# A change to a kernel

A Trainium2 kernel in raw Bass. Each change is traced through the code before it is run; then its result is given, and at the end why.

## The inputs

From the reference program:

~~~python
D_MODEL = 1024
BATCH = 1
SEQ = 256
DEPTH = 1
RWKV_HEADS = 8
RWKV_HEAD_DIM = 64
RWKV_WIDTH = RWKV_HEADS * RWKV_HEAD_DIM
DECAY_LORA = 64
ICLR_LORA = 64
GN_EPS = 64e-5
ATT_HEADS = 8
ATT_HEAD_DIM = 64
ATT_WIDTH = ATT_HEADS * ATT_HEAD_DIM
KV_LATENT = 128
IDX_HEADS = 8
IDX_HEAD_DIM = 64
TOPK_MAX = 256
Q_BLOCK = 128
NUM_BUCKETS = 32
MAX_DISTANCE = 128
NORM_EPS = 1e-6
COL_SIZES = (RWKV_WIDTH, RWKV_WIDTH, RWKV_WIDTH, DECAY_LORA, ICLR_LORA, RWKV_WIDTH,
             ATT_WIDTH, KV_LATENT, ATT_WIDTH, IDX_HEADS * IDX_HEAD_DIM, IDX_HEAD_DIM, IDX_HEADS,
             D_MODEL, D_MODEL)
N_SHIFT = 3 * RWKV_WIDTH + DECAY_LORA + ICLR_LORA
N_IN = sum(COL_SIZES)
CHUNK = 64
HG_HEADS = 8
HG_DK = 128
HG_DV = D_MODEL // HG_HEADS
HG_KW = HG_HEADS * HG_DK
HG_VW = HG_HEADS * HG_DV
FOX_HEADS = 8
FOX_DH = 128
FOX_W = FOX_HEADS * FOX_DH
MEM_LEN = 256
MEM_HEADS = 4
MEM_DH = D_MODEL // MEM_HEADS
D_FF = 2816
N_BRANCH = 2
EPS = 1e-6
IN_COLS = sum(IN_SPLITS)
def setup_inputs(seed=0):
    out = dict(first_inputs(seed))
    for name, value in second_inputs(seed + 1).items():
        if name != "x":
            out[name + "_2"] = value
    return out
def setup_inputs(seed=0):
    import zlib
    import numpy as np
    out = dict(_drawn_inputs(seed))
    spreads = {}
    factors = {'ada_b': 3.415,
     'norm_g': 3.047,
     'w2': 6.171,
     'k_k': 37.719,
     'k_a': 4.816,
     'lnx_g': 21.274,
     'lnx_b': 46.533,
     'kv_norm_g': 8.0,
     'rel_bias': 4.063,
     'b_gate_2': 8.0,
     'ffn2_pre_g_2': 3.097,
     'ffn2_post_g_2': 4.234}
    for name, (base, spread) in spreads.items():
        noise = np.random.default_rng([zlib.crc32(name.encode()), seed]).standard_normal(out[name].shape)
        drawn = base * np.exp(spread * noise) if base else spread * noise
        out[name] = __import__('jax').numpy.asarray(drawn.astype(out[name].dtype))
    for name, factor in factors.items():
        out[name] = (out[name] * factor).astype(out[name].dtype)
    return out
~~~

## The kernel

This version passes the check below. Parts that the changes do not touch are left out, as marked.

~~~python
import math
from contextlib import ExitStack
import numpy as np
import concourse.bass as bass
from concourse import mybir
F32 = mybir.dt.float32
F32R = mybir.dt.float32r
U32 = mybir.dt.uint32
ALU = mybir.AluOpType
ACT = mybir.ActivationFunctionType
AX = mybir.AxisListType
P = 128
NRAW, NHL = 4, 3
# ... lines 14 to 16 left out
for _n, _w in [("c", 8), ("norm_g", 8), ("ada_b", 24), ("shift_mu", 13), ("w0", 4), ("a0", 4), ("k_k", 4),
# ... lines 18 to 20 left out
    VEC[_n] = (sum(w for _, w in VEC.values()), _w)
NVEC = sum(w for _, w in VEC.values())
CON = {}
for _n, _w in [("ident", 128), ("flip", 128), ("strict", 128), ("incl", 128), ("zero", 128), ("causal", 128),
               ("ones64", 128), ("off", 7 * 128), ("reset", 256), ("one", 256), ("eps", 4), ("hot", 384)]:
    CON[_n] = (sum(w for _, w in CON.values()), _w)
NCON = sum(w for _, w in CON.values())
def constants():
# ... lines 29 to 41 left out
    put("reset", np.broadcast_to(np.arange(256) % P != 0, (P, 256)))
    put("one", np.ones((P, 256)))
    put("eps", np.broadcast_to(np.array([1e-6, 64e-5, 4e-6, 0.0]), (P, 4)))
# ... lines 45 to 52 left out
class Engine:
# ... lines 54 to 63 left out
    def wait(self, *waits):
        for w in waits:
            for sem, v in (w if isinstance(w, list) else [w]):
                if v > self.seen.get(sem.name, 0):
# ... lines 68 to 81 left out
class Loader:
    def __init__(self):
        self.q, self.count = Engine(None, False), {}
    def __call__(self, out, in_, sem, *waits):
        self.q.wait(*waits)
        self.q.ops.append((lambda e: e.dma_start(out, in_), (sem, 16)))
        self.count[sem.name] = self.count.get(sem.name, 0) + 16
        return (sem, self.count[sem.name])
def program(nc, I, consts, vecs, out):
    ctx = ExitStack()
    with ctx:
# ... lines 93 to 102 left out
        V, A, G, T = (Engine(sem(n), s) for n, s in
                      [("s_vec", True), ("s_act", True), ("s_pool", True), ("s_pe", False)])
# ... lines 105 to 107 left out
        s_row = sem("s_row")
# ... lines 109 to 119 left out
        row = glob("row", [P, 1024])
        st = glob("st", [P, 16])
        PS = [ctx.enter_context(nc.psum_tensor(f"ps{i}", [P, 512], F32)) for i in range(8)]
        free = [[] for _ in range(8)]
        turn = {"main": 0, "side": 0}
        BANKS = {"main": [0, 1, 2, 3], "side": [4, 5, 6, 7]}
# ... lines 126 to 143 left out
        def tt(E, o, a, b, op, *w):
            return E(lambda e: e.tensor_tensor(o, a, b, op), *w)
        def ts(E, o, a, s1, s2, op0, op1, *w):
            if op1 is None:
                return E(lambda e: e.tensor_scalar(o, a, s1, None, op0), *w)
            return E(lambda e: e.tensor_scalar(o, a, s1, s2, op0, op1), *w)
        def stt(o, a, s, b, op0, op1, *w):
            return V(lambda e: e.scalar_tensor_tensor(out=o, in0=a, scalar=s, in1=b, op0=op0, op1=op1), *w)
        def act(o, a, f, *w, **kw):
            return A(lambda e: e.activation(o, a, f, **kw), *w)
        def cp(E, o, a, *w):
            if E is A:
                return act(o, a, ACT.Copy, *w)
            return E(lambda e: e.tensor_copy(o, a), *w)
        def mm(o, l, r, start, stop, *w, inc=False, skip=False):
            return T(lambda e: e.matmul(o, l, r, start=start, stop=stop, skip_group_check=skip), *w, inc=inc)
        def mm3(o, l, r, start, stop, *w, inc=False):
            mm(o, l[0], r[0], start, False, *w)
            mm(o, l[0], r[1], False, False)
            return mm(o, l[1], r[0], False, stop, inc=inc)
        def tr(o, a, *w, inc=False):
            return T(lambda e: e.transpose(o, a, ident), *w, inc=inc)
        def split(hi, lo, a, *w):
            t = cp(A, hi, a, *w)
            return tt(V, lo, a, hi, ALU.subtract, t)
        tasks, slabs = [], []
# ... lines 170 to 191 stand in the diff
                while left:
                    for g in list(left):
                        try:
                            next(g)
                        except StopIteration:
                            left.remove(g)
# ... lines 198 to 218 left out
        def prefetch():
            while ring["fetched"] < len(slabs):
                i = ring["fetched"]
                parts, shape, _ = slabs[i]
                old, w = i - NRAW, []
                if old >= 0:
                    if (use_tok if slabs[old][2] else lo_tok).get(old) is None:
# ... lines 226 to 232 left out
        def split_ahead(upto):
            while ring["split"] < min(upto, len(slabs)):
                i = ring["split"]
                if not slabs[i][2]:
                    c = len(place)
                    before = [j for j in place if place[j] == c - NHL]
                    if i >= ring["fetched"] or (before and before[0] not in use_tok):
# ... lines 240 to 243 left out
                    hi_tok[i] = cp(A, h[:, 0:n], r[:, 0:n], dma_tok[i], *[use_tok[j] for j in before])
                    lo_tok[i] = tt(G, l[:, 0:n], r[:, 0:n], h[:, 0:n], ALU.subtract, hi_tok[i])
# ... lines 246 to 261 left out
        def run_tasks():
            prefetch()
            for t in tasks:
                for _ in t() or ():
                    advance()
        def rms_rows(src, n, col, junk, *w, eps=0):
# ... lines 268 to 271 left out
            return V(lambda e: e.reciprocal(r, r), a)
        class Ready:
            def __init__(self, hi, lo):
                self.p, self.tok = (hi, lo), [[] for _ in range(hi.shape[1])]
        h_ = Ready(*hT)
        def norm(xn, tmp, src, g, *w, dst=h_, bias=None, scale=None, scaled=True):
            scale = scale or (lambda f: vcol(g, f))
            def rstd(t, junk):
# ... lines 280 to 282 left out
                return V(lambda e: e.reciprocal(r, r), a)
            v = list(w)
            if scaled:
                for t in range(2):
                    rstd(t, xn[:, t, :])
                    v = ts(V, xn[:, t, :], src[:, t, :], st[:, t:t + 1], None, ALU.mult, None)
# ... lines 289 to 292 left out
            for f0 in range(0, 8, 2):
                b = bank("side")
                for t in range(2):
                    for f in (f0, f0 + 1):
                        k = tr(PS[b][:, (f - f0) * 256 + t * 128:(f - f0) * 256 + t * 128 + 128],
                               src_[:, t, f * 128:f * 128 + 128], free[b], v, inc=True)
                if bias is None:
                    for f in (f0, f0 + 1):
                        a = act(dst.p[0][:, f, :], PS[b][:, (f - f0) * 256:(f - f0) * 256 + 256], ACT.Copy, k, scale=scale(f))
                for f in (f0, f0 + 1):
                    i = PS[b][:, (f - f0) * 256:(f - f0) * 256 + 256]
                    hi, lo = dst.p[0][:, f, :], dst.p[1][:, f, :]
                    if bias is None:
                        q = stt(lo, i, scale(f), hi, ALU.mult, ALU.subtract, a)
                    else:
                        o = tmp[:, f - f0, :]
                        q = ts(V, o, i, scale(f), bias(f), ALU.mult, ALU.add, k)
                        a = cp(A, hi, o, q)
                        q = tt(V, lo, o, hi, ALU.subtract, a)
                    dst.tok[f] = [a, q]
# ... lines 313 to 317 left out
        def run(gen):
            for _ in gen:
                pass
        row_free = [[]]
        def load_row(name):
# ... lines 323 to 325 left out
            row_tok[0] = load(row[:, :], a.rearrange("(a n) -> a n", a=1).broadcast_to([P, 1024]), s_row, *row_free[0])
        row_tok = [None]
        def post_evac(y, yg, t, n, p, m):
            c = slice(n * 512, n * 512 + 512)
            v = cp(V, y[:, t, c], p, m)
            tt(G, yg[:, t, c], y[:, t, c], row[:, c], ALU.mult, row_tok[0], v)
            return act(p, p, ACT.Square, v, accum_out=st[:, 8 + 2 * t + n:9 + 2 * t + n])
        def post(yg, t, half):
# ... lines 334 to 338 left out
            V(lambda e: e.reciprocal(r, r), a)
            row_free[0] = [g]
# ... lines 341 to 344 left out
        def tm_out(key, lhs, kh, evac, kind="main"):
# ... lines 346 to 349 left out
            for t in range(2):
                for k in range(2):
                    kk = 2 * kh + k
                    l = [z[:, kk, t * 128:t * 128 + 128] for z in lhs.p]
                    m = mm3(PS[bs[t]][:, :], l, (hi[:, k, :], lo[:, k, :]), kk == 0, kk == 7,
                            *(free[bs[t]] if kk == 0 else []), lhs.tok[kk], inc=(k == 1))
# ... lines 356 to 361 left out
        def fm_tiles(n, rhs, evac, nk=8, kind="main", hold=False):
            per = 8 // nk
            for j0 in range(0, n, 2):
                b = bank(kind)
                w = min(2, n - j0)
                for j in range(j0, j0 + w):
                    if j % per == 0:
                        held[0] = take()
                    hi, lo = held[0]
                    c0 = (j % per) * 128
                    for k in range(nk):
                        m = mm3(PS[b][:, (j - j0) * 256:(j - j0) * 256 + 256], (hi[:, k, c0:c0 + 128], lo[:, k, c0:c0 + 128]),
                                (rhs.p[0][:, k, :], rhs.p[1][:, k, :]), k == 0, k == nk - 1, free[b], rhs.tok[k],
                                inc=(k == nk - 1))
                        if k % 2 == 1 and not (k == nk - 1 and (j == j0 + w - 1 or (j + 1) % per == 0)):
                            yield
                    if ((j + 1) % per == 0 or j == n - 1) and not (hold and j == n - 1):
# ... lines 379 to 383 left out
        def attention(bufs, heads, logits, mask, vt, nkt, outp):
            z, pt, red = bufs
            pt_free = []
            for g in range(0, len(heads), 4):
                for t in range(2):
                    n = 128 * nkt[t]
                    for h0 in range(0, 4, 2):
                        b = bank("side")
# ... lines 392 to 396 left out
                        if m is None:
                            v = cp(V, z[t][:, h0:h0 + 2, :], i, k, pt_free)
                        else:
                            v = tt(V, z[t][:, h0:h0 + 2, :], i, m.unsqueeze(1).broadcast_to([P, 2, n]), ALU.add, k, pt_free)
                        free[b] = [v]
                        yield
                    mx, sm, rc = (red[:, t, q, :] for q in range(3))
                    zt = z[t]
                    v = V(lambda e, mx=mx, zt=zt: e.tensor_reduce(mx, zt[:, :, :], AX.X, ALU.max, negate=True))
                    for h in range(4):
                        a = act(zt[:, h, :], zt[:, h, :], ACT.Exp, v, bias=red[:, t, 0, h:h + 1],
# ... lines 408 to 414 stand in the diff
                        for j in range(nh):
                            for k in range(nkt[t]):
                                m = tr(PS[b][:, (j * nkt[t] + k) * 128:(j * nkt[t] + k) * 128 + 128],
                                       zt[:, h0 + j, k * 128:k * 128 + 128], v, free[b], inc=True)
                        o = pt[:, h0:h0 + nh, 0:nkt[t], t * 128:t * 128 + 128]
                        i = PS[b][:, :].rearrange("p (j k q) -> p j k q", j=nh, k=nkt[t])
                        c = cp(V, o, i, m, pt_free)
                        free[b] = [c]
                    yield
                for j in range(4):
                    h = heads[g + j]
                    b = bank("side")
                    if nkt[0] == 2:
                        mm(PS[b][:, 0:256], vt(h, 0), pt[:, j, 0, :], True, False, c, free[b])
                        m = mm(PS[b][:, 0:256], vt(h, 1), pt[:, j, 1, :], False, True, inc=True)
                    else:
                        mm(PS[b][:, 0:256], vt(h, 0), pt[:, j, 0, :], True, False, c, free[b])
                        m = mm(PS[b][:, 128:256], vt(h, 1), pt[:, j, 1, 128:256], False, True, inc=True)
# ... lines 433 to 468 left out
        def load_small():
# ... lines 470 to 473 left out
            load(kvg[:, :], I["kv_norm_g"].broadcast_to([P, 128]), s_misc)
            load(hot[:, :], consts[0:32, NC:NC + 384], s_misc)
            small["t"] = load(relb[:, :], I["rel_bias"], s_misc)
        def distance_bias():
            b = bank("side")
            m = mm(PS[b][0:8, 0:384], relb[:, :], hot[:, :], True, True, small["t"], free[b], inc=True)
            q = cp(V, biasv[:, :], PS[b][0:8, 0:384], m)
# ... lines 481 to 496 left out
        S = M1
# ... lines 498 to 503 left out
        def ada_cols(j):
            z = j % 2
            o = acc[:, z, :]
            for kh in range(2):
                w = take()
                for k in range(4):
                    if kh + k == 0:
                        v = ts(V, o, w[:, 0, :], cs[:, 0:1], None, ALU.mult, None, acc_free[z])
# ... lines 512 to 519 left out
            for f in range(2):
                m = mm(o[:, f:f + 1], acc[:, z, f * 128:f * 128 + 128], ones1[:, :], True, True, v, w, inc=True)
            acc_free[z] = row_free[0] = [m]
# ... lines 523 to 532 left out
        for j in range(8):
# ... lines 534 to 537 left out
            if j in (3, 5):
                do(lambda: next(first["n"]))
# ... lines 540 to 546 left out
        R = {}
        def open_rwkv():
# ... lines 549 to 556 left out
            for n in ("bt", "kt", "bonus"):
# ... lines 558 to 562 left out
            for n in ("c", "lw", "a", "kkn"):
# ... lines 564 to 568 left out
        def shifted(t0):
            def evac(j0, p, m):
# ... lines 571 to 573 left out
                a = cp(A, u, p, m, R.get(("u", z), []))
                tt(V, d[:, :, 1:256], u[:, :, 0:255], u[:, :, 1:256], ALU.subtract, a)
                v = ts(V, d[:, :, 0:1], u[:, :, 0:1], -1.0, None, ALU.mult, None)
# ... lines 577 to 580 left out
                R["tok"] = v
# ... lines 582 to 588 left out
        def rwkv():
            r, k, v_, wa = R["rkv"][:, 0:4, :], R["rkv"][:, 4:8, :], R["rkv"][:, 8:12, :], R["rkv"][:, 12, :]
            AR, bt, kt, c, lw, a, kkn = (R[n] for n in ("AR", "bt", "kt", "c", "lw", "a", "kkn"))
            sq = kt
            t = act(wa[0:64, :], wa[0:64, :], ACT.Tanh, R["tok"])
            for dst, p0, cb in ((lw, 0, "w0"), (a, 64, "a0")):
                for f in range(0, 4, 2):
                    b = bank("side")
                    for j in range(2):
                        m = mm(PS[b][:, j * 256:j * 256 + 256], w2a2[p0:p0 + 64, (f + j) * 128:(f + j) * 128 + 128],
                               wa[p0:p0 + 64, :], True, True, t, small["t"], free[b], inc=True)
# ... lines 600 to 606 stand in the diff
                ts(V, kkn[:, f, :], k[:, f, :], vcol("k_k", f), None, ALU.mult, None)
            for f in range(0, 4, 2):
                b = bank("side")
                for j in range(2):
                    m = mm(PS[b][:, j * 256:j * 256 + 256], C("ones64"), sq[:, f + j, :], True, True, s, free[b], inc=True)
                n = act(bt[:, f:f + 2, :], PS[b][:, :].rearrange("p (j t) -> p j t", j=2), ACT.Sqrt, m)
                free[b] = [n]
# ... lines 614 to 627 stand in the diff
            v = tt(V, lw[:, :, :], c[:, :, :], lw[:, :, :], ALU.subtract)
            mid = R["mid"][:, :].rearrange("p (f c) -> p f c", c=2)
# ... lines 630 to 642 stand in the diff
                yield
            sq = kkn
            for f in range(4):
                v = stt(sq[:, f, :], r[:, f, :], vcol("r_k", f), k[:, f, :], ALU.mult, ALU.mult, R["tok"])
            yield
            for f in range(0, 4, 2):
                b = bank("side")
                for j in range(2):
                    m = mm(PS[b][:, j * 256:j * 256 + 256], C("ones64"), sq[:, f + j, :], True, True, v, free[b], inc=True)
# ... lines 652 to 654 left out
            for t in range(2):
                b = bank("side")
                for f in range(4):
                    m2 = tr(PS[b][:, f * 128:f * 128 + 128], v_[:, f, t * 128:t * 128 + 128], v, free[b], inc=True)
                vt_tok = cp(A, R["VT"][:, t, :], PS[b][:, :], m2)
# ... lines 660 to 680 left out
            for g in range(2):
                for src, dst in ((bt, TB), (kt, TK)):
                    for i in range(4):
                        h = 4 * g + i
                        p0, f = (h % 2) * 64, h // 2
                        b = bank("side")
                        for c_ in range(2):
                            m = mm(PS[b][:, c_ * 256:c_ * 256 + 256], src[p0:p0 + 64, f, c_ * 128:c_ * 128 + 128],
                                   AR[p0:p0 + 64, f, c_, :, :].rearrange("p a t -> p (a t)"), True, True, v, free[b], inc=True)
                        o = dst[:, 2 * i:2 * i + 2, :, :].rearrange("p c a t -> p c (a t)")
                        q = V(lambda e, o=o, b=b: e.copy_predicated(
# ... lines 692 to 698 stand in the diff
                def halves(buf, l, c):
                    return buf.rearrange("p n (a c b) -> p (n a) c b", c=2, b=1 << l)[:, :, c, :]
                def half(buf, n, l, c):
                    return buf[:, n, :].rearrange("p (a c b) -> p a c b", c=2, b=1 << l)[:, :, c, :]
                def out(b, n, l):
# ... lines 704 to 709 left out
                w_tok = None
                for q4 in range(2):
                    b = bank("side")
                    for j in range(4):
                        m = mm(PS[b][:, j * 128:j * 128 + 128], OF[:, 4 * q4 + j, :], ident, True, True, o_tok, free[b], inc=True)
                    w_tok = tt(V, W[:, 4 * q4:4 * q4 + 4, :], PS[b][:, :].rearrange("p (j t) -> p j t", j=4),
# ... lines 716 to 722 stand in the diff
                        m = mm(out(b, n, l), OF[:, n, :], half(W, n, l, 0), True, True, o_tok, w_tok, free[b], inc=True)
                    x_tok = cp(A, halves(X1, l, 0), all_out(b, l), m, z_tok)
                    free[b] = [x_tok]
                    if l < 6:
                        o_tok = tt(V, OF, TT, off(l + 1), ALU.mult, m)
                    yield
                    if l < 6:
                        b2 = bank("side")
                        for n in range(NM):
                            m2 = mm(out(b2, n, l), WT[:, n, :], half(X1, n, l, 0), True, True, x_tok, wt_tok, free[b2], inc=True)
                    b = bank("side")
                    for n in range(NM):
                        m = mm(out(b, n, l), X1[:, n, :], half(WT, n, l, 1), True, True, x_tok, wt_tok, free[b], inc=True)
                    if l < 6:
                        zc = X1.rearrange("p n (a c d b) -> p (n a) c d b", c=2, d=2, b=1 << l)[:, :, 1, 0, :]
                        z_tok = G(lambda e, zc=zc: e.memset(zc, 0.0), m)
                        ws = halves(W, l, 0)
                        w_tok = tt(V, ws, ws, all_out(b2, l), ALU.add, m2)
                        free[b2] = [w_tok]
# ... lines 742 to 748 stand in the diff
                    for s_, src in enumerate((bt, kt)):
                        m = tr(PS[b][:, (2 * s_ + j) * 128:(2 * s_ + j) * 128 + 128], src[:, 2 * g + j, 0:128], free[b], inc=True)
                bt_tok = cp(A, btT[:, :, :, :].rearrange("p s j k -> p (s j k)"), PS[b][:, :], m)
                free[b] = [bt_tok]
                s_tok = []
                for c_ in range(2):
                    bb = [bank("side"), bank("side")]
                    for i in range(4):
                        h = 4 * g + i
                        p0, f = (h % 2) * 64, h // 2
                        b = bb[i % 2]
                        o = PS[b][:, (i // 2) * 64:(i // 2) * 64 + 64]
                        m = mm(o, TK[:, 2 * i + c_, 0, :], VT[:, c_, h * 64:h * 64 + 64], True, c_ == 0, free[b], vt_tok, wt_tok, inc=True)
                        if c_ == 1:
                            m = mm(o, AR[p0:p0 + 64, f, 1, 0, :], S0[p0:p0 + 64, f - 2 * g, :], False, True, s_tok, inc=True)
                    for z, b in enumerate(bb):
                        q = cp(V, XU[:, 0, z:4:2, :], PS[b][:, 0:128].rearrange("p (i v) -> p i v", i=2), m)
                        free[b] = [q]
                    yield
                    b = bank("side")
                    for i in range(4):
                        m = mm(PS[b][:, i * 64:i * 64 + 64], WT[:, 2 * i + c_, :], XU[:, 0, i, :], True, True, q, wt_tok, free[b], inc=True)
                    q = cp(V, XU[:, 1, :, :], PS[b][:, 0:256].rearrange("p (i v) -> p i v", i=4), m)
                    free[b] = [q]
                    yield
                    bb = [bank("side"), bank("side")]
                    for i in range(4):
                        h = 4 * g + i
                        p0, f = (h % 2) * 64, h // 2
                        b = bb[i % 2]
                        o = PS[b][:, (i // 2) * 64:(i // 2) * 64 + 64]
                        mm(o, TB[:, 2 * i + c_, 1, :], XU[:, 1, i, :], True, False, q, free[b])
                        m = mm(o, TK[:, 2 * i + c_, 1, :], VT[:, c_, h * 64:h * 64 + 64], False, c_ == 0, inc=True)
                        if c_ == 1:
                            m = mm(o, AR[p0:p0 + 64, f, 1, 1, :], S0[p0:p0 + 64, f - 2 * g, :], False, True, inc=True)
                    for z, b in enumerate(bb):
                        y_tok = cp(A, Y[:, c_, 4 * g + z:4 * g + 4:2, :], PS[b][:, 0:128].rearrange("p (i v) -> p i v", i=2), m)
                        free[b] = [y_tok]
                    if c_ == 0:
                        b = bank("side")
                        for j in range(2):
                            o = PS[b][:, j * 128:j * 128 + 128]
                            mm(o, btT[:, 0, j, :], XU[:, 1, 2 * j:2 * j + 2, :].rearrange("p i v -> p (i v)"), True, False, bt_tok, free[b])
                            m = mm(o, btT[:, 1, j, :], VT[:, 0, (4 * g + 2 * j) * 64:(4 * g + 2 * j + 2) * 64], False, True, inc=True)
                        for j in range(2):
                            for p0 in (0, 64):
                                q = ts(V, S0[p0:p0 + 64, j, :], PS[b][p0:p0 + 64, j * 128 + p0:j * 128 + p0 + 64],
# ... lines 796 to 804 left out
            ts(V, mu[:, 0, :], mu[:, 0, :], 1.0 / 64, None, ALU.mult, None)
            v = tt(V, yv, yv, mu[:, 0, :].unsqueeze(2).broadcast_to([P, 16, 64]), ALU.subtract)
# ... lines 807 to 809 left out
            V(lambda e: e.reciprocal(mu[:, 1, :], mu[:, 1, :]), q)
            v = tt(V, yv, yv, mu[:, 1, :].unsqueeze(2).broadcast_to([P, 16, 64]), ALU.mult)
# ... lines 812 to 814 left out
            for f in range(0, 4, 2):
                b = bank("side")
# ... lines 817 to 832 left out
        def copy_fm(dst, t0):
            return lambda j0, p, m: cp(V, dst[:, t0 + j0:t0 + j0 + p.shape[1], :], p, m)
# ... lines 835 to 842 left out
        def ki_cols():
            def evac(j0, p, m):
                cp(V, kiT[64:128, :], p[64:128, 0, :], m)
                return cp(V, kiT[0:64, :], p[0:64, 1, :])
# ... lines 847 to 854 left out
            free[b] = [cp(V, wi[:, :, :], PS[b][:, 0:16].rearrange("p (t h) -> p t h", t=2), m)]
        def ckv_cols():
# ... lines 857 to 865 left out
            free[b] = [cp(V, lat[:, :, :], PS[b][:, 0:256].rearrange("p (t c) -> p t c", t=2), m)]
            yield
        def dsa():
            qabs, rl, top = DSA["qabs"], DSA["rl"], DSA["top"]
            hk, sc, wk = ([DSA[f"{n}{t}"] for t in range(2)] for n in ("hk", "sc", "wk"))
            olT = row[:, 512:1024].rearrange("p (z t) -> p z t", z=2)
            v = rms_rows(lat, 128, 4, rl[:, 0, 0, 0:128], R["dsa in"])
            for t in range(2):
                v = stt(lat[:, t, :], lat[:, t, :], st[:, 4 + t:5 + t], kvg[:, :], ALU.mult, ALU.mult, small["t"])
            b = bank("side")
            for t in range(2):
# ... lines 877 to 883 stand in the diff
                    p0 = (h % 2) * 64
                    m = mm(PS[b][:, j * 256:j * 256 + 256], wukT[p0:p0 + 64, h // 2 + j, :], qT[p0:p0 + 64, h // 2 + j, :],
                           True, True, R["dsa in"], free[b], inc=True)
                qa_tok = act(qabs[:, h:h + 3:2, :], PS[b][:, :].rearrange("p (j t) -> p j t", j=2), ACT.Copy, m, scale=0.125)
                free[b] = [qa_tok]
            yield
            rl_free = [[], []]
            for t in range(2):
                n = 128 * (t + 1)
                for h in (0, 1, 4, 5):
                    b = bank("side")
                    z = h % 2
                    for j in range(2):
                        p0 = z * 64
                        m = mm(PS[b][:, j * n:j * n + n], qiT[p0:p0 + 64, h // 2 + j, t * 128:t * 128 + 128],
# ... lines 899 to 902 left out
                    for j in range(2):
                        if h + j == 0:
                            v = ts(V, sc[t][:, :], r[:, 0, :], wi[:, t, 0:1], None, ALU.mult, None, a)
                        else:
                            v = stt(sc[t][:, :], r[:, j, :], wi[:, t, h + 2 * j:h + 2 * j + 1], sc[t][:, :], ALU.mult, ALU.add, a)
                    rl_free[z] = [v]
                    yield
                s, w = sc[t], wk[t]
                tt(V, s[:, n - 128:n], s[:, n - 128:n], C("causal"), ALU.add)
                for i in range(8):
# ... lines 913 to 920 stand in the diff
                yield
            def logits(h, t, o):
                n = 128 * (t + 1)
                mm(o, qabs[:, h, t * 128:t * 128 + 128], latT[:, 0:n], True, False, lat_tok, qa_tok, DSA["t_hk"])
                return mm(o, C("flip"), hk[t][:, h, :], False, True, inc=True)
            ol_free = [[], []]
            def outp(h, p, m):
                a = cp(A, olT[:, h % 2, :], p, m, ol_free[h % 2])
                b = bank("side")
                p0 = (h % 2) * 64
                k = mm(PS[b][p0:p0 + 64, 0:256], wuv[:, h * 64:h * 64 + 64], olT[:, h % 2, :], True, True, a, free[b], inc=True)
                ol_free[h % 2] = [k]
                y = zb[p0:p0 + 64, h // 2, :]
                free[b] = [tt(V, y, PS[b][p0:p0 + 64, 0:256], y, ALU.mult, k)]
                return a
            yield from attention(([DSA["z0"], rl[:, :, :, :].rearrange("p a b k -> p (a b) k")],
                                  qq[:, :, :].rearrange("p (j k) t -> p j k t", k=2), DSA["red"]),
                                 list(range(8)), logits, lambda t: wk[t][:, :], lambda h, kt_: lat[:, kt_, :], (1, 2), outp)
        g_rw = rwkv()
        g_ds = dsa()
# ... lines 941 to 966 left out
        def finish_a():
# ... lines 968 to 976 left out
            YA["a"].tok = [[k, A.last()]] * 4
# ... lines 978 to 989 left out
        def finish_b():
            k = split(YA["b"].p[0][:, :, :], YA["b"].p[1][:, :, :], zb[:, :, :], V.last())
            YA["b"].tok = [[k, A.last()]] * 4
# ... lines 993 to 995 left out
        def br_b(t0):
            def evac(j0, p, m):
# ... lines 998 to 1002 left out
                h_.tok[f] = h_.tok[f + 1] = [q, A.last()]
# ... lines 1004 to 1007 left out
        def wo_evac(t0):
            def evac(j0, p, m):
                z = (t0 // 2) % 2
                for j in range(2):
                    v = ts(V, YA["m"][:, z, j, :], p[:, j, :], gate[:, t0 + j:t0 + j + 1], None, ALU.mult, None, m,
                           YA.get(z, []))
                b = bank("side")
# ... lines 1015 to 1029 left out
        def after_block1():
            v = V.last()
            for t in range(2):
# ... lines 1033 to 1035 left out
                V(lambda e, r=r: e.reciprocal(r, r), a)
                k = stt(x[:, t, :], x[:, t, :], r, row[:, :], ALU.mult, ALU.mult, row_tok[0])
            row_free[0] = [k]
# ... lines 1039 to 1042 left out
        def ffn(tag, w_in_, w_down, pre, post_row):
# ... lines 1044 to 1058 left out
            def turn_over():
# ... lines 1060 to 1063 left out
                b = bank("side")
# ... lines 1065 to 1071 left out
                a = cp(A, hi, p, m)
                free[b] = [tt(V, lo, p, hi, ALU.subtract, a)]
                L["pend"] = None
            for u in range(11):
                def evac(t, p, m, u=u):
                    r = st[:, t:t + 1]
                    a = act(L["sg"][:, t, :], p[:, 0:256], ACT.Silu, m, L["r"], scale=r)
                    v = stt(L["ac"][:, u % 2, t, :], p[:, 256:512], r, L["sg"][:, t, :], ALU.mult, ALU.mult, a,
                            L.get("acfree", []))
# ... lines 1081 to 1083 left out
                def unit(kh, u=u, ev=evac):
                    run(tm_out(f"f{tag}{u}", h_, kh, ev))
# ... lines 1086 to 1090 left out
            def down(kk):
                if kk == 0:
                    turn_over()
                    L["bk"] = [bank("main") for _ in range(4)]
# ... lines 1095 to 1118 left out
        def mix_start():
# ... lines 1120 to 1129 left out
            H = Z["H"] = Scope()
            for n in ("b", "q", "k", "E"):
# ... lines 1132 to 1136 left out
            v = tt(V, lb[:, 0, :], vcol("hg_lb_logits_2", 0, 8), vcol("hg_lb_logits_2", 8, 8), ALU.subtract)
            a = act(lb[:, 0, :], lb[:, 0, :], ACT.Sigmoid, v)
            ts(V, lb[:, 1, :], lb[:, 0, :], -1.0, 1.0, ALU.mult, ALU.add, a)
            cp(V, Z["sel"][:, :, :], con[0:8, CON["ident"][0]:CON["ident"][0] + 8].unsqueeze(2).broadcast_to([8, 8, 128]))
        do(mix_start)
        def f_evac(t0):
            def evac(j0, p, m):
                a = act(Z["k"][:, t0:t0 + 2, :], p, ACT.Sigmoid, m)
                for j in range(2):
                    f = t0 + j
                    v = ts(V, Z["E"][:, f, :], Z["k"][:, f, :], Z["lb"][:, 1, f:f + 1], Z["lb"][:, 0, f:f + 1],
                           ALU.mult, ALU.add, a)
                ts(V, Z["k"][:, t0:t0 + 2, :], Z["E"][:, t0:t0 + 2, :], -1.0, 1.0, ALU.mult, ALU.add)
# ... lines 1150 to 1155 left out
        def tm_copy(key, dst):
            for n in range(2):
                def evac(t, p, m, n=n):
                    return cp(V, dst()[:, t, n * 512:n * 512 + 512], p, m)
                yield n, evac
        def hgrn():
            b_, q_, k_, E = Z["b"], Z["q"], Z["k"], Z["E"]
            H = Z["H"]
            AD = H("AD", [P, 8, 2, 128])
            AX_ = H("AXc", [P, 8, 128])
            a = act(E[:, :, :], E[:, :, :], ACT.Ln, V.last())
            for f in range(8):
# ... lines 1168 to 1178 stand in the diff
                    if l is None:
                        return ap
# ... lines 1181 to 1187 stand in the diff
                            s = slice(t * 128, t * 128 + 128)
                            o = PS[b][:, (2 * j + t) * n:(2 * j + t) * n + n]
                            if l is not None:
                                o = o.rearrange("p (a b) -> p a b", b=B)
                            m = mm(o, lhs[:, f + j, s], odd(rhs[:, f + j, s]), True, True, tok, free[b], inc=True)
                    o = AD[:, f:f + per // 2, :, :].rearrange("p j t n -> p (j t) n")
                    d = PS[b][:, :].rearrange("p (j n) -> p j n", j=per)
                    k = mask.unsqueeze(1).broadcast_to([P, per, 128])
                    if l is not None:
                        o = o.rearrange("p j (a c b) -> p j a c b", c=2, b=B)[:, :, :, 1, :]
                        d = d.rearrange("p j (a b) -> p j a b", b=B)
# ... lines 1199 to 1243 stand in the diff
                yield
            for t in range(2):
                for f in range(0, 8, 4):
                    b = bank("side")
                    for j in range(4):
                        h = f + j
                        o = PS[b][:, j * 128:j * 128 + 128]
                        m = mm(o, AD[:, h, t, :], i_[:, t, h * 128:h * 128 + 128], True, t == 0, c, Z["i done"], free[b], inc=True)
                        if t == 1:
                            m = mm(o, AX_[:, h, :], i_[:, 0, h * 128:h * 128 + 128], False, True, inc=True)
                    v = cp(V, o_[:, t, f * 128:f * 128 + 512], PS[b][:, :], m)
                    free[b] = [v]
                yield
            junk = E[:, 0:4, :].rearrange("p f t -> p (f t)")
            rms_rows(o_, 1024, 6, junk, v)
            for t in range(2):
                v = ts(V, o_[:, t, :], o_[:, t, :], st[:, 6 + t:7 + t], None, ALU.mult, None)
            while not Z.get("ga done"):
                yield
            for f in range(0, 8, 2):
                b = bank("side")
# ... lines 1265 to 1275 left out
        for n, ev in tm_copy("i", lambda: Z["i"]):
            tmslabs(w2, [(2048 + 512 * n, 512)], lambda kh, n=n, ev=ev: tm_out(f"i{n}", h_, kh, ev))
# ... lines 1278 to 1285 left out
        for n, ev in tm_copy("v", lambda: Z["vb"]):
            tmslabs(w2, [(6144 + 512 * n, 512)], lambda kh, n=n, ev=ev: tm_out(f"v{n}", h_, kh, ev))
        def fb_cols():
            def evac(j0, p, m):
# ... lines 1290 to 1293 left out
                act(t1, t1, ACT.Exp, scale=-1.0)
                a = act(t1, t1, ACT.Ln, bias=C("one", 0, 1, rows=8))
                stt(xx, xx, 0.0, t1, ALU.min, ALU.subtract, a)
                V(lambda e: e.tensor_tensor_scan(nc_, C("one", rows=8), xx, 0.0, ALU.mult, ALU.add))
                ts(V, lf[:, 3, :], nc_, -1.0, None, ALU.mult, None)
# ... lines 1299 to 1301 left out
        def fox():
            def logits(h, t, o):
                n = 128 * (t + 1)
                mm(o, Z["qb"][:, h, t * 128:t * 128 + 128], Z["kb"][:, h, 0:n], True, False, Z["fox in"])
                return mm(o, Z["sel"][:, h, :], Z["lf"][:, 3, 0:n], False, True, inc=True)
            def mask(t):
                return C("causal") if t == 0 else con[:, CON["zero"][0]:CON["zero"][0] + 256]
            def outp(h, p, m):
                return cp(V, Z["qb"][:, h, :], p, m)
# ... lines 1311 to 1313 left out
        def tm_view(key, f0=0):
            return Z[key][:, f0:f0 + 8, :].rearrange("p f t -> p (f t)").rearrange("p (t n) -> p t n", t=2)
# ... lines 1316 to 1325 left out
        def end_hgrn():
# ... lines 1327 to 1331 left out
            Z["oa"].tok = [[k, A.last()]] * 8
# ... lines 1333 to 1344 left out
        def split_b():
            k = split(Z["oa"].p[0][:, :, :], Z["oa"].p[1][:, :, :], Z["qb"][:, :, :], V.last(), T.last())
            Z["oa"].tok = [[k, A.last()]] * 8
            Z["mem"] = load(tm_view("kb"), I["mem_2"].rearrange("a (t p) d -> p (a t) d", p=P), s_misc, fence())
        do(split_b)
        def br2b(t0):
            def evac(j0, p, m):
# ... lines 1352 to 1355 left out
                h_.tok[t0] = h_.tok[t0 + 1] = [q, A.last()]
# ... lines 1357 to 1361 left out
        def post_slabs(w, key, lhs, y, yg):
            for n in range(2):
                tmslabs(w, [(512 * n, 512)], lambda kh, n=n: tm_out(
                    f"{key}{n}", lhs(), kh, lambda t, p, m: post_evac(tm_view(y), tm_view(yg), t, n, p, m)))
# ... lines 1366 to 1389 left out
        def mem_attention():
# ... lines 1391 to 1394 left out
            for t in range(2):
                for h0 in (0, 2):
                    b = bank("side")
                    for j in range(2):
                        h = h0 + j
                        for d in range(2):
                            m = mm(PS[b][:, j * 256:j * 256 + 256], Z["qb"][:, 2 * h + d, t * 128:t * 128 + 128],
                                   Z["kb"][:, 2 * h + d, :], d == 0, d == 1, t0, free[b], inc=(d == 1))
                    free[b] = [cp(V, z[t][:, h0:h0 + 2, :], PS[b][:, :].rearrange("p (j k) -> p j k", j=2), m)]
                yield
            for t in range(2):
# ... lines 1406 to 1408 left out
                for h in range(4):
                    a = act(zt[:, h, :], zt[:, h, :], ACT.Exp, v, bias=red[:, t, 0, h:h + 1], accum_out=red[:, t, 1, h:h + 1])
                V(lambda e, rc=rc, sm=sm: e.reciprocal(rc, sm), a)
                v = tt(V, zt[:, :, :], zt[:, :, :], rc.unsqueeze(2).broadcast_to([P, 4, 256]), ALU.mult)
                yield
                for h0 in (0, 2):
                    b = bank("side")
# ... lines 1416 to 1419 left out
                    c = cp(V, pt[:, h0:h0 + 2, :, t * 128:t * 128 + 128],
# ... lines 1421 to 1423 left out
            while not Z.get("v done"):
                yield
            for f in range(0, 8, 2):
                b = bank("side")
                for j in range(2):
                    for k in range(2):
                        m = mm(PS[b][:, j * 256:j * 256 + 256], Z["vb"][:, k, (f + j) * 128:(f + j) * 128 + 128],
# ... lines 1431 to 1433 left out
                a = cp(A, hi, i, m)
                q = tt(V, lo, i, hi, ALU.subtract, a)
                Z["oa"].tok[f] = Z["oa"].tok[f + 1] = [a, q]
# ... lines 1437 to 1440 left out
        for n, ev in tm_copy("mv", lambda: Z["vb"]):
            tmslabs(wkv, [(1024 + 512 * n, 512)], lambda kh, n=n, ev=ev: tm_out(f"mv{n}", Z["oa"], kh, ev))
# ... lines 1443 to 1459 left out
        def _(e):
            load.q.play(e)
        @block.vector
        def _(e):
            V.play(e)
        @block.scalar
        def _(e):
            A.play(e)
        @block.gpsimd
        def _(e):
            G.play(e)
        @block.tensor
        def _(e):
# ... lines 1473 to 1502 left out
~~~

## The check

Each version is built for the chip and then run in the instruction-level simulator with its race detector on. The run must end, and the outputs must be finite and agree with the reference within bounds. A version can fail by a data race, a semaphore race, a deadlock, NaN or inf, wrong values, a read of memory that it has not written, or a refusal by the build. The simulator fills memory that was never written with NaN and refuses most reads of bytes that still belong to an earlier tile.

## Change 1, to the kernel above

~~~diff
--- before.py
+++ after.py
@@ -170,22 +170,16 @@
         def slab(parts, shape, plain=False):
             slabs.append((parts, shape, plain))
         side = []
-        step_turn = [0]
         def beside(*gens):
             def go():
-                side[:] = [[g, 0] for g in gens]
+                before = dict((id(g), n) for g, n in side)
+                side[:] = [[g, before.get(id(g), 0)] for g in gens]
             tasks.append(go)
         def advance():
-            for _ in side:
-                s = side[step_turn[0] % len(side)]
-                step_turn[0] += 1
+            for s in side:
                 s[1] -= 1
                 if s[1] <= 0:
-                    try:
-                        s[1] = next(s[0]) or 1
-                        return
-                    except StopIteration:
-                        s[1] = 0
+                    s[1] = next(s[0], None) or 2
         def finish(*gens):
             def go():
                 left = list(gens)
@@ -408,7 +402,7 @@
                                 accum_out=red[:, t, 1, h:h + 1])
                     V(lambda e, rc=rc, sm=sm: e.reciprocal(rc, sm), a)
                     v = tt(V, zt[:, :, :], zt[:, :, :], rc.unsqueeze(2).broadcast_to([P, 4, n]), ALU.mult)
-                    yield
+                    yield 8
                     for h0 in range(0, 4, 4 // nkt[t]):
                         b = bank("side")
                         nh = 4 // nkt[t]
@@ -600,7 +594,7 @@
                     for j in range(2):
                         q = act(dst[:, f + j, :], PS[b][:, j * 256:j * 256 + 256], ACT.Sigmoid, m, bias=vcol(cb, f + j))
                     free[b] = [q]
-            yield
+                yield 3
             for f in range(4):
                 s = act(sq[:, f, :], k[:, f, :], ACT.Square, scale=vcol("k_k", f))
             for f in range(4):
@@ -614,14 +608,16 @@
             ts(V, lw[:, :, :], lw[:, :, :], -math.exp(-0.5), None, ALU.mult, None, q)
             for f in range(4):
                 V(lambda e, f=f: e.tensor_tensor_scan(c[:, f, :], C("reset"), lw[:, f, :], 0.0, ALU.mult, ALU.add))
-            yield
-            ts(V, bt[:, :, :], bt[:, :, :], 1e-12, None, ALU.max, None, n)
-            V(lambda e: e.reciprocal(bt[:, :, :], bt[:, :, :]))
-            tt(V, kkn[:, :, :], kkn[:, :, :], bt[:, :, :], ALU.mult)
+            yield 4
+            for f in range(4):
+                ts(V, bt[:, f, :], bt[:, f, :], 1e-12, None, ALU.max, None, n)
+                V(lambda e, f=f: e.reciprocal(bt[:, f, :], bt[:, f, :]))
+                tt(V, kkn[:, f, :], kkn[:, f, :], bt[:, f, :], ALU.mult)
+                yield 4
             for f in range(4):
                 ts(V, bt[:, f, :], a[:, f, :], -1.0, vcol("k_a", f), ALU.add, ALU.mult)
             stt(k, bt[:, :, :], 1.0, k, ALU.add, ALU.mult)
-            yield
+            yield 4
             cv = c[:, :, :].rearrange("p f (c t) -> p (f c) t", c=2)
             cp(V, R["mid"][:, :], cv[:, :, 63])
             tt(V, cv, cv, R["mid"][:, :].unsqueeze(2).broadcast_to([P, 8, 128]), ALU.subtract)
@@ -630,13 +626,14 @@
             v = tt(V, R["esc"][:, :], c[:, :, 127], mid[:, :, 1], ALU.add)
             ARv = AR[:, :, :, :, :].rearrange("p f c a t -> p (f c) a t")
             act(R["esc"][:, :], R["esc"][:, :], ACT.Exp, v)
+            yield 4
             a0 = act(ARv[:, :, 0, :], lw[:, :, :].rearrange("p f (c t) -> p (f c) t", c=2), ACT.Exp)
             a1 = act(ARv[:, :, 1, :], cv, ACT.Exp)
             a2 = act(kt[:, :, :], c[:, :, :], ACT.Exp, scale=-1.0)
             tt(V, bt[:, :, :], kkn[:, :, :], a[:, :, :], ALU.mult)
             stt(ARv[:, :, 0, :], ARv[:, :, 0, :], -1.0, kkn[:, :, :].rearrange("p f (c t) -> p (f c) t", c=2),
                 ALU.mult, ALU.mult, a0)
-            yield
+            yield 5
             tt(V, bt[:, :, :], bt[:, :, :], kt[:, :, :], ALU.mult, a2)
             tt(V, kt[:, :, :], kt[:, :, :], k, ALU.mult)
             while not R.get("r and v"):
@@ -692,7 +689,7 @@
                             o, tri.unsqueeze(1).broadcast_to([P, 2, 256]), PS[b][:, :].rearrange("p (c n) -> p c n", c=2)),
                             m, zt, war)
                         free[b] = [q]
-                    yield
+                        yield 2
                 off = lambda l: C("off", 128 * l, 128).unsqueeze(1).broadcast_to([P, NM, 128])
                 idb = ident.unsqueeze(1).broadcast_to([P, NM, 128])
                 TT = TB[:, :, 0, :]
@@ -716,7 +713,7 @@
                                ident.unsqueeze(1).broadcast_to([P, 4, 128]), ALU.add, m)
                     free[b] = [w_tok]
                 o_tok = tt(V, OF, TT, off(1), ALU.mult, m)
-                yield
+                yield 3
                 for l in range(1, 7):
                     b = bank("side")
                     for n in range(NM):
@@ -742,7 +739,7 @@
                     ws = halves(WT, l, 1)
                     wt_tok = tt(V, ws, ws, all_out(b, l), ALU.add, m)
                     free[b] = [wt_tok]
-                    yield
+                    yield 3
                 x_free = [m]
                 b = bank("side")
                 for j in range(2):
@@ -877,7 +874,7 @@
                 m = tr(PS[b][:, t * 128:t * 128 + 128], lat[:, t, :], v, free[b], inc=True)
             lat_tok = cp(V, latT[:, :], PS[b][:, 0:256], m)
             free[b] = [lat_tok]
-            yield
+            yield 2
             for h in (0, 1, 4, 5):
                 b = bank("side")
                 for j in range(2):
@@ -913,8 +910,8 @@
                     src = s if i == 0 else w
                     V(lambda e, src=src: e.max(top[:, :], src[:, :]))
                     V(lambda e, src=src, w=w: e.match_replace(w[:, :], top[:, :], src[:, :], GONE))
-                    if i % 4 == 3:
-                        yield
+                    if i % 2 == 1:
+                        yield 2 + t
                 ts(V, w[:, :], w[:, :], -2.0e38, NEG, ALU.is_ge, ALU.mult)
                 tt(V, w[:, n - 128:n], w[:, n - 128:n], C("causal"), ALU.add)
             while not R.get("za zb"):
@@ -1168,11 +1165,7 @@
                 v = V(lambda e, f=f: e.tensor_tensor_scan(b_[:, f, :], C("reset"), E[:, f, :], 0.0, ALU.mult, ALU.add), a)
             zt = G(lambda e: e.memset(AD[:, :, :, :], 0.0))
             yield
-            bv = b_[:, :, :].rearrange("p f t -> p (f t)")
-            qv = q_[:, :, :].rearrange("p f t -> p (f t)")
-            kv = k_[:, :, :].rearrange("p f t -> p (f t)")
-            ev = E[:, :, :].rearrange("p f t -> p (f t)")
-            def masked(l, lhs, rhs, tok):
+            def masked(l, lhs, rhs, tok, part=range(8)):
                 B = 64 if l is None else 1 << l
                 mask = (ident if l is None else C("off", 128 * l, 128)).bitcast(U32)
                 def odd(ap):
@@ -1181,7 +1174,7 @@
                     return ap.rearrange("p (a c b) -> p a c b", c=2, b=B)[:, :, 1, :]
                 per = 4 if l is None else 8
                 n = 512 // per
-                for f in range(0, 8, per // 2):
+                for f in range(part[0], part[0] + len(part), per // 2):
                     b = bank("side")
                     for j in range(per // 2):
                         for t in range(2):
@@ -1199,45 +1192,45 @@
                         k = odd(mask).unsqueeze(1).broadcast_to([P, per, 64 // B, B])
                     c = V(lambda e, o=o, d=d, k=k: e.copy_predicated(o, k, d), m, zt)
                     free[b] = [c]
-                    if f == 0:
-                        yield m
-                yield m
+                    yield m
             for m in masked(None, k_, q_, V.last()):
                 yield
+            e_free = [m, m]
             for l in range(8):
                 B = 1 << l
-                w = m
-                if l < 7:
-                    pv = bv.rearrange("p (n z) -> p n z", z=2 * B)
-                    pe = ev.rearrange("p (n z) -> p n z", z=2 * B)
-                    n = 1024 // B
-                    ref = pv[:, :, B - 1:B].broadcast_to([P, n, B])
-                    tt(V, pe[:, :, 0:B], ref, pv[:, :, 0:B], ALU.subtract, w)
-                    v = tt(V, pe[:, :, B:2 * B], pv[:, :, B:2 * B], ref, ALU.subtract)
-                    a = act(ev, ev, ACT.Exp, v)
-                else:
-                    v = tt(V, E[:, :, 0:128], b_[:, :, 127:128].broadcast_to([P, 8, 128]), b_[:, :, 0:128], ALU.subtract, w)
-                    pe = E[:, :, :].rearrange("p f (n z) -> p (f n) z", z=256)
-                    act(E[:, :, 128:256], b_[:, :, 128:256], ACT.Exp, w)
-                    a = act(E[:, :, 0:128], E[:, :, 0:128], ACT.Exp, v)
-                    n = 8
-                pk = kv.rearrange("p (n z) -> p n z", z=2 * B)
-                pq = qv.rearrange("p (n z) -> p n z", z=2 * B)
-                tt(V, pe[:, :, 0:B], pe[:, :, 0:B], pk[:, :, 0:B], ALU.mult, a)
-                v = tt(V, pe[:, :, B:2 * B], pe[:, :, B:2 * B], pq[:, :, B:2 * B], ALU.mult)
-                yield
-                if l < 7:
-                    for m in masked(l, E, E, v):
-                        yield
-                else:
-                    for f in range(0, 8, 4):
+                for g in range(2):
+                    f0 = 4 * g
+                    part = lambda z: z[:, f0:f0 + 4, :].rearrange("p f t -> p (f t)")
+                    ev = part(E)
+                    if l < 7:
+                        pv, pe, pk, pq = (part(z).rearrange("p (n z) -> p n z", z=2 * B) for z in (b_, E, k_, q_))
+                        ref = pv[:, :, B - 1:B].broadcast_to([P, 512 // B, B])
+                        tt(V, pe[:, :, 0:B], ref, pv[:, :, 0:B], ALU.subtract, e_free[g])
+                        v = tt(V, pe[:, :, B:2 * B], pv[:, :, B:2 * B], ref, ALU.subtract)
+                        a = act(ev, ev, ACT.Exp, v)
+                    else:
+                        pe, pk, pq = (part(z).rearrange("p (n z) -> p n z", z=256) for z in (E, k_, q_))
+                        e_, bb = E[:, f0:f0 + 4, :], b_[:, f0:f0 + 4, :]
+                        v = tt(V, e_[:, :, 0:128], bb[:, :, 127:128].broadcast_to([P, 4, 128]), bb[:, :, 0:128], ALU.subtract,
+                               e_free[g])
+                        act(e_[:, :, 128:256], bb[:, :, 128:256], ACT.Exp, e_free[g])
+                        a = act(e_[:, :, 0:128], e_[:, :, 0:128], ACT.Exp, v)
+                    yield 3
+                    tt(V, pe[:, :, 0:B], pe[:, :, 0:B], pk[:, :, 0:B], ALU.mult, a)
+                    v = tt(V, pe[:, :, B:2 * B], pe[:, :, B:2 * B], pq[:, :, B:2 * B], ALU.mult)
+                    yield 3
+                    if l < 7:
+                        for m in masked(l, E, E, v, range(f0, f0 + 4)):
+                            e_free[g] = m
+                            yield 1
+                    else:
                         b = bank("side")
                         for j in range(4):
-                            m = mm(PS[b][:, j * 128:j * 128 + 128], E[:, f + j, 0:128], E[:, f + j, 128:256], True, True,
+                            m = mm(PS[b][:, j * 128:j * 128 + 128], E[:, f0 + j, 0:128], E[:, f0 + j, 128:256], True, True,
                                    v, free[b], inc=True)
-                        c = cp(V, AX_[:, f:f + 4, :], PS[b][:, :].rearrange("p (j n) -> p j n", j=4), m)
+                        c = cp(V, AX_[:, f0:f0 + 4, :], PS[b][:, :].rearrange("p (j n) -> p j n", j=4), m)
                         free[b] = [c]
-                    yield
+                        yield
             o_ = b_[:, :, :].rearrange("p f t -> p (f t)").rearrange("p (t n) -> p t n", t=2)
             i_ = Z["i"]
             while not Z.get("i done"):
~~~

### Trace

1. Hunks in order.
- a: `beside` keeps counters; `advance` steps every side generator whose counter reaches 0, and a bare `yield` or an exhausted generator gives 2.
- b: `attention`: `yield 8` after the normalise; touches `zt`, `pt`, side banks.
- c: `rwkv`: the yield moves inside the `f` loop, between the sigmoid banks.
- d: `bt`/`kkn` normalise split per `f` with yields; other yields get counts.
- e: new `yield 4` between the `esc` Exp and `a0`.
- f: `TB`/`TK` yield moves into the `i` loop.
- g: counts on the inversion yields and on the `latT` yield.
- h: `dsa` top-k yields at every odd `i`.
- i: `hgrn`: `bv, qv, kv, ev` removed, `masked` gains `part`, and each level is split into halves `g` of `E`, `b_`, `k_`, `q_`, with `e_free[g]`; `AX_` is filled per half.

2. Hunk a. `next(s[0], None) or 2` covers exhaustion, so a finished generator is polled harmlessly. `while not R.get(...)`: `yield` loops poll every second call. The `finish` loop runs `next(g)` until `StopIteration` and ignores the yielded numbers, so every generator completes. A generator blocked on a flag emits nothing. A token exists only after its producer is queued, so every wait points backward in emission order and no cycle forms. What changes is the interleaving with the main tasks and between the two side generators.

3. Slower progress against main tasks. Could a main task now consume a side result before it is emitted? Results are gated by `finish` and by flags such as `"r and v"`, `"za zb"`, `"i done"`, `"ga done"`. Much of the task list is in lines 941 to 966 and 1316 to 1344, nearly all of which are left out. The printed flags only hold generators back, and later arrival satisfies them.

4. Side banks across new yields. `bank("side")` hands out 4 to 7; a yield between `bank()` and `free[b] = ...` would let another generator write a live bank.
- Hunk c: the yield follows `free[b] = [q]`.
- Hunk f: the yield follows `free[b] = [q]`.
- `masked`: `yield m` follows `free[b] = [c]`.
- `l == 7`: the yield follows `free[b] = [c]`.
- The two `yield 3` in `hgrn` come before any bank is taken.
No bank is held open over a new yield.

5. Hunk c. Trips: `(lw,0)`, `(lw,2)`, `(a,0)`, `(a,2)`, each waiting on `t`, `small["t"]`, `free[b]`. After the loop `q` is the last Sigmoid, a local of `rwkv`, and `ts(V, lw, ..., q)` waits on it. A is built as `("s_act", True)` against `("s_pe", False)`; the body of `Engine` is left out. The token is a count on `s_act`, which the last Sigmoid raises past the earlier ones. Foreign A instructions in between do not alter that.

6. Hunk d. For f = 0 to 3, `ts(V, bt[:, f, :], ..., n)` waits on `n`, the Sqrt that wrote `bt[:, 2:4, :]`, issued after the one for `bt[:, 0:2, :]`. Max, reciprocal and multiply are elementwise on [128, 256], so the values equal the whole-tile form. The read-after-write chain on V relies on the same flag `("s_vec", True)` as the unsplit lines, which also pass no token. The overwrite `bt[:, f, :] = (a - 1) * k_a` is emitted after all four trips.

7. Hunk e. `a0`, `a1`, `a2` carry no token and follow `act(R["esc"], ..., v)` on A. That instruction waits on `v`, the V add emitted after the writes of `lw` and `cv`. `wait` records the value in `seen`, and A's later instructions sit behind it in the queue. Instructions inserted by the yield add waits and remove none. `a2` overwrites `kt` (alias `sq`, read by the `ones64` matmuls): `m` → `n` → V's `ts(..., n)` → `v` → A closes that hazard.

8. Hunk h. A yield at odd `i` falls after a `max`/`match_replace` pair, never between them, and `top` belongs to `dsa` alone. The eight rounds are unchanged. Hunks b and g alter only counts; `v`, `lat_tok`, `o_tok`, `wt_tok` are generator locals.

9. Hunk i, shapes. `part(z)` is [128, 1024]. With `z = 2B`, n = 512/B: l = 0 gives 512 × 2, l = 6 gives 8 × 128, and `ref` broadcasts to `[P, 512 // B, B]`, matching `pv[:, :, 0:B]`. The old count 1024/B belonged to 2048 columns, so the halving agrees. At l = 7, B = 128, `z=256` gives n = 4, and `pe[:, :, 0:128]` pairs with `pk`; `bb[:, :, 127:128]` broadcasts to [128, 4, 128]. The lambda `part` captures `f0` and the generator expressions are unpacked at once, inside the same trip. Do later printed lines use the removed names? `o_` and `junk` are built from `b_` and `E` directly.

10. `masked` ranges. With l = None: per = 4, f = 0, 2, 4, 6, four banks, and `m` ends as the last matmul. With l set: per = 8, step 4; `range(0, 4, 4)` gives f = 0 and `range(4, 8, 4)` gives f = 4, one bank each, reading `E[:, f:f+4]` only and writing `AD[:, f:f+4]`. All eight heads are covered at each level. The parameter `part` in `masked` is its own local and does not clash with the lambda.

11. Hazards on `E`, per half.
- l = 0: `e_free = [m, m]`. The first write of `pe` follows the scans that read `E` on V; the scans waited on the Ln `a`.
- l = 1, g = 0: the subtract waits on `e_free[0]`, the last matmul reading `E[:, 0:4]` at l = 0. The Trainium skill, "TensorE: Matmul & The Clock Gate", states that matmuls finish in program order, so the earlier ones are done too.
- `act(ev, ev, Exp, v)` waits on the second subtract; the multiply waits on `a`; the matmuls wait on `tok = v`.
- l = 7, g = 1: the subtract writes `E[:, 4:8, 0:128]` after `e_free[1]` from l = 6. The A write of `E[:, 4:8, 128:256]` waits on `e_free[1]` itself, and that matmul waited on the V multiplies of l = 6, which covers the write-after-write.
- The second multiply reads the half written by the first `act`; V has already waited on `a`, the later A count.
Every edge has a token.

12. After the loop. `c` in `hgrn` is now the `AX_` copy for g = 1, the last V instruction of the levels, and the output matmuls wait on it, which covers `AD` and `AX_`. `o_` overwrites `b_`, last read on A at l = 7: `a` → V multiply → later V copy orders it. `junk` in `E[:, 0:4]` is written after `v`, which waited on later matmuls. No new tile is allocated.

13. Weighing. No shape, bank or wait fault turned up in the printed lines. The remaining exposure is the new interleaving against scratch shared between generators, such as `st` and `olT` in `row`, whose set-up is left out. The riskiest new access is the per-half overwrite of `E`, closed by `e_free[g] = m`. The forecast is a pass, with a data race as the most likely alternative.

Verdict before the run: it passes the check (chance of passing: 77 in 100).

### Result

The version failed with a data race.

~~~text
RaceCondition: Single-core race (core 0)
WRITE(row) without proper synchronization with prior op READ(row) which is PE instruction #1894, but this WRITE is only synchronized with PE instructions through #1885. The current op is SDMA packets on HWDGE queue of SP (qSPDynamicHW) engines 0,1,2,3,4,5,6,7,8,9,10,11,12,13,14,15 (#96 on engine 0).
Prior Instruction I-8761 :  PE Matmult wait:S[s_vec]>=383 out=[dt.float32@ps7_set:[[512, 64], [1, 256]]] in=[dt.float32@row_set+512:[[1024, 128], [1, 256]], dt.float32@wuv_set+384:[[512, 128], [1, 64]]] start_tensor_calc=True stop_tensor_calc=True tile_size=(128, 64) tile_position=(0, 0)  update:S[s_pe]++1
Current Instruction I-282 :  SP DMACopy wait:S[s_pe]>=586 out=[dt.float32@row_set:[[1024, 128], [1, 1024]]] in=[dt.float32@in_final_g_set:[[0, 128], [1, 1024]]] queue=qSPDynamicHW mode=Copy oob_is_err=True cce_op=AluOpType.bypass single_packet=False ant_dge_precooked=True  update:S[s_row]+=16
~~~

## Trying a fix

The prior READ is `outp` in `dsa` with h = 6: `wuv_set+384` is 6 * 64, and `row_set+512` is `olT[:, 0, :]`. The current WRITE is the `final_g` load over all of `row`. `load_row` waits only on `row_free[0]`; `ada_cols` puts its last matmul there, while `outp` records its reader only in `ol_free`. The `s_pe` 586 that the load waits for is likely that `ada_cols` matmul. Before the change the ada matmul likely came later in PE order and covered `olT` by luck; hunk a's `advance` and the added counts delay `dsa` past it. The load must also wait for the last `olT` reader. Publishing `k` in `outp` does so under any interleaving, and a later `ada_cols` token covers `k` too.

~~~diff
--- before.py
+++ after.py
@@ -927,5 +927,5 @@
                 p0 = (h % 2) * 64
                 k = mm(PS[b][p0:p0 + 64, 0:256], wuv[:, h * 64:h * 64 + 64], olT[:, h % 2, :], True, True, a, free[b], inc=True)
-                ol_free[h % 2] = [k]
+                ol_free[h % 2] = row_free[0] = [k]
                 y = zb[p0:p0 + 64, h // 2, :]
                 free[b] = [tt(V, y, PS[b][p0:p0 + 64, 0:256], y, ALU.mult, k)]
~~~

The final `k`, for head 7, follows #1894 and the ada matmuls on PE, so the load waits for both halves of `olT`; no wait points forward if the load is emitted after `dsa` finishes. Its place is left out: were it earlier, `outp` would still overwrite the row. Replacing the token is safe if only PE tokens stood there, as the printed `ada_cols` suggests. Another race hidden by this one, on interleaved scratch, remains possible; a pass is likelier. Chance of passing: 82 in 100.

The patched version passed the check.

The pass confirms that the `final_g` load needed a wait that covers the last `olT` reader; the patched version was not run on a chip. The added token can change the wait of that load only if `load_row` is called after `outp` has set it, so the pass also shows that the load is emitted after the matmul of #1894. It does not confirm that `s_pe` 586 belongs to `ada_cols`, nor where that matmul stood before the change, both guesses at left-out lines. The words "under any interleaving" in the try go too far: the token protects only a load emitted after `outp`, and only while no token that leaves `k` uncovered replaces it in `row_free[0]`. The patch cures the fault. It gives up only an overlap of the load with those reads, which was never safe, and keeps every hunk. The printed code shows no second place to mend.

## Why change 1 failed

The rule that decides the case: a buffer lent to a generator and read there by one engine may be overwritten from another engine's queue only after a wait that covers its last reader. It follows from `olT` being a view of `row`, which `load_row` fills behind `*row_free[0]` alone. No printed line protected these lines before the change; likely the faster side schedule emitted the `outp` matmuls before the PE instruction that the load waits on.

A chip is exposed too (not run): the Trainium skill, "Trainium Architecture — The Big Picture", says that engines synchronize only through semaphores, so the matmul could read `final_g` values as `olT`.

The trace in hindsight. Step 13 named the place and dropped it: "scratch shared between generators, such as `st` and `olT` in `row`, whose set-up is left out". For `olT` that is false: the alias, the load's wait on `*row_free[0]`, and `outp` setting only `ol_free[h % 2] = [k]` are all printed. The other party is the DMA of `load_row`, which no printed line of a side generator calls. Listing the printed assignments of `row_free[0]` (`ada_cols`, `post`, `after_block1`) would have shown none for `dsa`, which is where the patched version adds one. The same step called the per-half overwrite of `E` the riskiest new access, and the fault was not there.

Step 3 asked only "Could a main task now consume a side result before it is emitted?" and not whether a main task could overwrite a buffer that a slower generator still reads. Step 8 closed hunks b and g as altering "only counts", yet counts move emission points, and `yield 8` sits ahead of `outp`.

Step 1 misplaces hunk c: by its indentation `yield 3` sits in the `for dst, p0, cb` loop, after the `f` loop, not inside it. This did not bear on the failure.

To carry over. When a change alters how interleaved generators are paced, list every buffer a generator borrows from the main tasks and check that the wait of the next main-task write covers its last reader, by that reader's token or a later one that implies it, DMA loads included.
